# A change to a kernel

A Trainium2 kernel in raw Bass. Each change is traced through the code before it is run; then its result is given, and at the end why.

## The inputs

From the reference program:

~~~python
D_MODEL = 1024
BATCH = 1
SEQ = 256
DEPTH = 2
GRID_W = 64
CTX_LEN = 256
MIX_HALF = D_MODEL // 2
RET_HEADS = 4
RET_DV = MIX_HALF // RET_HEADS
RET_DK = RET_DV // 2
RET_DECAY_BASE = 5
GLA_HEADS = 4
GLA_DV = MIX_HALF // GLA_HEADS
GLA_DK = GLA_DV // 2
GLA_GATE_RANK = 16
GLA_GATE_TAU = 16.0
SCAN_CHUNK = 64
RET_QK = RET_HEADS * RET_DK
RET_V = RET_HEADS * RET_DV
GLA_QK = GLA_HEADS * GLA_DK
GLA_V = GLA_HEADS * GLA_DV
EVEN_SPLITS = (RET_QK, RET_QK, RET_V, RET_V, GLA_QK, GLA_QK, GLA_V, GLA_V, 2 * GLA_GATE_RANK)
EVEN_PROJ = 2 * RET_QK + 2 * RET_V + 2 * GLA_QK + 2 * GLA_V + 2 * GLA_GATE_RANK
ATT_HEAD_DIM = 64
ATT_Q_HEADS = D_MODEL // ATT_HEAD_DIM
ATT_GROUP = 4
ATT_KV_HEADS = ATT_Q_HEADS // ATT_GROUP
WINDOW = 128
ATT_BLOCK = 128
ATT_QW = ATT_Q_HEADS * ATT_HEAD_DIM
ATT_KVW = ATT_KV_HEADS * ATT_HEAD_DIM
ATT_PROJ = ATT_QW + 2 * ATT_KVW
ROPE_BASE = 10000.0
D_FF = 4 * D_MODEL
DEEPNORM_ALPHA = (2.0 * DEPTH) ** 0.25
LN_EPS = 1e-5
RMS_EPS = 1e-6
def setup_inputs(seed=0):
    out = dict(first_inputs(seed))
    for name, value in second_inputs(seed + 1).items():
        if name != "x":
            out[name + "_2"] = value
    return out
def setup_inputs(seed=0):
    import zlib
    import numpy as np
    out = dict(_drawn_inputs(seed))
    spreads = {}
    factors = {'ev_gla_gk_b': 8.0,
     'ev_gla_norm_g': 8.0,
     'od_sink': 8.0,
     'norm1_g_2': 4.004,
     'norm2_g_2': 7.382,
     'lb_logits_2': 7.178,
     'rec_out_g_2': 8.0,
     'q_norm_g_2': 8.0,
     'k_norm_g_2': 8.0,
     'idx_k_norm_g_2': 6.263,
     'idx_k_norm_b_2': 7.14,
     'attn_out_g_2': 8.0,
     'b_rg_2': 8.0,
     'b_re_2': 28.753}
    for name, (base, spread) in spreads.items():
        noise = np.random.default_rng([zlib.crc32(name.encode()), seed]).standard_normal(out[name].shape)
        drawn = base * np.exp(spread * noise) if base else spread * noise
        out[name] = __import__('jax').numpy.asarray(drawn.astype(out[name].dtype))
    for name, factor in factors.items():
        out[name] = (out[name] * factor).astype(out[name].dtype)
    return out
~~~

## The kernel

This version passes the check below. Parts that the changes do not touch are left out, as marked.

~~~python
from contextlib import ExitStack
import numpy as np
import concourse.bass as bass
from concourse import mybir
ALU = mybir.AluOpType
ACT = mybir.ActivationFunctionType
AX = mybir.AxisListType
F32 = mybir.dt.float32
I32 = mybir.dt.int32
P = 128
D = 1024
KC = D // P
T = 256
NT = 4
X0 = 2
# ... lines 16 to 18 left out
RMS_EPS = 1e-6
RING = 4
BANKS = 8
HD = 64
NEXP = 16
SLOTS = 64
# ... lines 25 to 35 left out
    at = 0
# ... lines 37 to 44 left out
LEVELS = [64, 32, 16, 8, 4, 2, 1]
# ... lines 46 to 84 left out
        same = (r // (2 * size)) == (t // (2 * size))
# ... lines 86 to 92 left out
    bucket = np.where(rel > 0, 16, 0) + np.where(n < 8, n, np.minimum(large, 15))
    hot = (bucket[None, :] == np.arange(NBUCKET)[:, None]).astype(np.float32)
    return {"const_main": c, "const_rope": rope, "const_levels": lv, "const_buckets": hot}
def _deal(chunks, counts):
# ... lines 97 to 107 stand in the diff
def vectors(l):
    return 2 if l < 2 else 1
def slot_of(i):
    return (i + 3) % RING
# ... lines 112 to 132 left out
def build(nc, I, out):
# ... lines 134 to 142 left out
    with ExitStack() as ctx:
# ... lines 144 to 147 left out
        psum = ctx.enter_context(nc.psum_tensor("psum", [P, BANKS, 512], F32))
        wring = sb("wring", [P, RING, KC, 512])
# ... lines 150 to 152 left out
        gate = sb("gate", [P, 2, D])
# ... lines 154 to 158 left out
        small = sb("small", [P, 592])
        slot_i = sb("slot_i", [P, 4], I32)
        table_i = sb("table_i", [P, 2 * SPILLS], I32)
        hT = wide[:, 0:KC * 512].rearrange("p (k n) -> p k n", k=KC)
        tmp = wide[:, KC * 512:]
        def cst(name, rows=P):
            a, b = CONST_COLS[name]
            return const[0:rows, a:b]
        ident = cst("ident")
        def region(base, at, *shape):
            n = int(np.prod(shape))
            v = base[:, at:at + n]
            if len(shape) == 1:
                return v
            names = "abcd"[:len(shape)]
            return v.rearrange(f"p ({' '.join(names)}) -> p {' '.join(names)}",
                               **{names[i]: shape[i] for i in range(1, len(shape))})
        CARRY = {(0, 1): 0, (0, 2): 1, (0, 3): 2, (1, 0): 3, (1, 3): 4, (1, 2): 5}
        qkT = region(big, 0, 8, 512)
# ... lines 178 to 196 stand in the diff
        ktok = region(lnb[:, :, :].rearrange("p a b -> p (a b)"), 0, 8, P)
        passing = region(lnb[:, :, :].rearrange("p a b -> p (a b)"), 1536, 512)
        gkw = region(gate[:, :, :].rearrange("p a b -> p (a b)"), 0, 512)
        la_ret = region(gate[:, :, :].rearrange("p a b -> p (a b)"), 512, 512)
        normg = region(gate[:, :, :].rearrange("p a b -> p (a b)"), 1024, P)
        theta = region(gate[:, :, :].rearrange("p a b -> p (a b)"), 1152, 8)
        dec = region(gate[:, :, :].rearrange("p a b -> p (a b)"), 1160, NT, 2, 4, 3)
        lrT = region(gate[:, :, :].rearrange("p a b -> p (a b)"), 1280, 512)
# ... lines 205 to 216 left out
        sinkb = region(small, 0, 16)
        mx1 = region(small, 16, 4)
        negm1 = region(small, 576, 2, 4)
        den1 = region(small, 24, 32)
        sexp1 = region(small, 584, 2, 4)
# ... lines 222 to 228 stand in the diff
        rsig = region(big, 3072, 4, T)
        rv = region(big, 4096, 2, 512)
        rg = region(big, 5120, 2, 512)
# ... lines 232 to 295 left out
        oh = region(lnb_flat, 1024, 2, 2, NEXP)
# ... lines 297 to 333 left out
        bank_full = sem("bank_full")
# ... lines 335 to 338 left out
        mix0_in = sem("mix0_in")
# ... lines 340 to 357 left out
        gkw_ready = sem("gkw_ready")
        laret_ready = sem("laret_ready")
        theta_exp = sem("theta_exp")
        zlog_ready = sem("zlog_ready")
        kd_ready = sem("kd_ready")
        carried_ready = sem("carried_ready")
        y_ready = sem("y_ready")
        mod_summed = sem("mod_summed")
        sq_ready = sem("sq_ready")
# ... lines 367 to 420 left out
        def full(name):
            return bank_no[name] + 1
        def bank(name):
            return psum[:, bank_no[name] % BANKS, :]
        def freed(name):
            return bank_freed[bank_no[name] % BANKS]
        def moved(name):
            return freed(name), bank_no[name] // BANKS + 1
        def bank_of(name, n):
            return bank(name).rearrange("p (a n) -> p a n", a=n)
# ... lines 431 to 434 left out
        def _(pe):
            count, uses = [0], [0]
            def claim(name):
                i = count[0]
                count[0] += 1
                assert name not in bank_no
                bank_no[name] = i
                if i >= BANKS:
                    pe.wait_ge(bank_freed[i % BANKS], i // BANKS)
                return psum[:, i % BANKS, :]
            def weights(key):
                i = load_no[key]
                pe.wait_ge(w_landed[slot_of(i)], 16 * (i // RING + 1))
                return wring[:, slot_of(i), :, :]
            def mm(o, a, b, first=True, last=True):
                return nc.tensor.matmul(o, a, b, start=first, stop=last)
# ... lines 451 to 468 left out
            def open_sums(chunk):
                if chunk is None:
                    return []
                l, m = chunk
                V = vectors(l)
                n = SUMMED.index(chunk)
                done = sum(vectors(x) for x, _ in SUMMED[:n + 1])
# ... lines 476 to 482 stand in the diff
                    last = mm(sums[k][0], sums[k][1], cst("ones"))
                    if k == len(sums) - 1:
                        last.then_inc(bank_full, 1)
            def gate_rows(l, half):
                pe.wait_ge(modc_ready, l + 2)
                for c in range(2):
                    for v in ((0, 1) if l == 0 else (1,)):
                        o = claim(f"gate{l}{half}{c}{v}")
                        for j in range(4):
                            col = modc[:, l, 24 * half + 16 + 4 * c + j, 1 - v:2 - v]
                            last = mm(o[:, j * P:(j + 1) * P], col.to_broadcast([P, P]), ident)
                        last.then_inc(bank_full, 1)
            def release(key):
                slot_free[load_no[key]] = (bank_full, count[0])
# ... lines 497 to 512 left out
            def features(name, w, f, lo, hi, chunk=None):
                sums = open_sums(chunk)
                o = claim(name)
                for k in range(KC):
                    take_sum(sums, k)
                    last = mm(o[:, 0:hi - lo], w[:, k, f * P:(f + 1) * P], hT[:, k, lo:hi], k == 0, k == KC - 1)
                last.then_inc(bank_full, 1)
            def tokens(name, w, t, width=512, at=0, chunk=None):
                sums = open_sums(chunk)
                o = claim(name)
                for k in range(KC):
                    take_sum(sums, k)
                    last = mm(o[:, 0:width], hT[:, k, t * P:(t + 1) * P], w[:, k, at:at + width], k == 0, k == KC - 1)
                last.then_inc(bank_full, 1)
            def out_project(l, y, tiles):
                for n, t in enumerate(tiles):
                    pe.wait_ge(*moved(f"yT{l}{t if l < 2 else n}0"))
                    pe.wait_ge(*moved(f"yT{l}{t if l < 2 else n}1"))
                    for c in range(2):
                        w = weights((f"out{l}", c))
                        o = claim(f"out{l}{c}{t}")
                        for k in range(KC):
                            last = mm(o, y[:, k, n * P:(n + 1) * P], w[:, k, :], k == 0, k == KC - 1)
                        last.then_inc(bank_full, 1)
                        if t == tiles[-1]:
                            release((f"out{l}", c))
            def turn_y(l, src, t, n):
                for b in range(2):
                    o = claim(f"yT{l}{t}{b}")
                    for j in range(4):
                        k = 4 * b + j
                        last = turn(o[:, j * P:(j + 1) * P], src[:, n, k * P:(k + 1) * P])
                    last.then_inc(bank_full, 1)
            def mlp(l, tiles):
                lo = 0
# ... lines 548 to 553 left out
                for half in range(2):
                    outs = [claim(f"down{l}{half}{t}") for t in tiles]
# ... lines 556 to 571 left out
            o = claim("cols")
            turn(o[:, 0:96], rows1[0:96, :])
            turn(o[:, 96:192], rows2[0:96, :]).then_inc(bank_full, 1)
            pe.wait_ge(csilu_ready, 1)
            mod_rows()
# ... lines 577 to 599 stand in the diff
                    for hp in range(2):
                        a = src[:, dr * 256 + hp * P:dr * 256 + (hp + 1) * P]
                        last = mm(o[:, (2 * dr + hp) * P:(2 * dr + hp + 1) * P], a, cst(cum))
                last.then_inc(bank_full, 1)
                o = claim(f"dec{name}")
                for dr, (cum, dc) in enumerate((("cum_f", "dec_f"), ("cum_b", "dec_b"))):
                    for hp in range(2):
# ... lines 607 to 631 stand in the diff
                    pe.wait_ge(*moved(f"ktok{t}{dr}"))
                for dr in range(2):
                    if (dr, t) in ((0, 3), (1, 2)):
                        continue
                    o = claim(f"kv{t}{dr}")
                    for hp in range(4):
                        for j in range(2):
                            last = mm(o[j * HD:(j + 1) * HD, hp * P:(hp + 1) * P],
# ... lines 640 to 674 stand in the diff
            wait_h("mlp0")
            mlp(0, range(4))
            pe.wait_ge(x_ready, 8)
# ... lines 678 to 695 left out
            for b in range(5):
# ... lines 697 to 699 left out
                src = q_raw[:, 2 * b:2 * b + 2, :] if b < 4 else k_raw
                mm(o, cst("perm"), src).then_inc(bank_full, 1)
# ... lines 702 to 704 left out
            def window_logits(i, g):
                for a in range(4):
# ... lines 707 to 712 left out
                    mm(o[:, far:far + P], ident, cst(f"win{i}"), False, True).then_inc(bank_full, 1)
# ... lines 714 to 929 left out
            def add_late(i):
                pe.wait_ge(ysb_ready, i + 1)
                for t in range(2):
                    for n in range(2):
                        rows = slice(n * SLOTS, (n + 1) * SLOTS)
# ... lines 935 to 953 left out
        def _(sp):
            sp.dma_start(const[:, :], I["const_main"]).then_inc(consts_in, 16)
            for rows, at, src in ((rows1, 40, I["b_mod"][0:1]), (rows1, 88, I["lb_logits_2"]),
                                  (rows2, 0, I["b_mod"][1:2]), (rows2, 48, I["b_ada_2"][0:1])):
                n = src.shape[0] * src.shape[1] // P
                sp.dma_start(rows[at:at + n, :], rows_of(src)).then_inc(rows_in, 16)
            def source(key):
# ... lines 961 to 968 left out
                if name.startswith("up"):
                    return I["mlp_w1"][l][:, c * 512:(c + 1) * 512]
                if name.startswith("down"):
# ... lines 972 to 977 stand in the diff
                    sp.wait_ge(*slot_free[i - RING])
                src = source(key)
                sp.dma_start(wring[:, slot_of(i), :, 0:src.shape[1]],
                             src.rearrange("(k p) n -> p k n", p=P)).then_inc(w_landed[slot_of(i)], 16)
            def load_up(e):
# ... lines 983 to 987 left out
                for w, src in enumerate((I["w1_2"], I["w3_2"])):
                    sp.dma_start(w13_ring[e % 2][:, w], src[0, e].rearrange("(k p) n -> p k n", p=P)).then_inc(w13_in[e % 2], 16)
            def load_down(e):
                if e < 2:
                    sp.wait_ge(bank_full, full("yT211"))
# ... lines 993 to 1030 left out
        def _(pool):
            steps = [0]
            def step(ins):
                steps[0] += 1
                ins.then_inc(pool_step, 1)
                pool.wait_ge(pool_step, steps[0])
            step(nc.gpsimd.memset(gkw[0:33, :], 0.0))
            nc.gpsimd.memset(lrT[32:33, :], 1.0).then_inc(gkw_ready, 1)
            pool.dma_start(gkw[0:16, 0:256], I["ev_gla_gk_w"][0, 0]).then_inc(mix0_in, 16)
            pool.dma_start(gkw[16:32, 256:512], I["ev_gla_gk_w"][0, 1]).then_inc(mix0_in, 16)
            pool.dma_start(gkw[32:33, :], I["ev_gla_gk_b"].rearrange("a b c -> a (b c)")).then_inc(mix0_in, 16)
            pool.dma_start(normg, I["ev_gla_norm_g"].to_broadcast([P, P])).then_inc(mix0_in, 16)
            pool.dma_start(theta, I["ev_ret_theta"].rearrange("a b c -> a (b c)").to_broadcast([P, 8])).then_inc(mix0_in, 16)
            pool.dma_start(sinkb, I["od_sink"].to_broadcast([P, 16])).then_inc(sink_in, 16)
            pool.wait_ge(gkw_ready, 1)
            step(nc.gpsimd.memset(half_neg, -0.5))
            roots = [0]
            def inverse_roots(aps):
                for a in aps:
                    roots[0] += 1
                    pool.wait_ge(rate_ready, roots[0])
                    nc.gpsimd.tensor_tensor(a, a, half_neg[:, 0:a.shape[1]], ALU.pow).then_inc(rate_done, 1)
            def norm_vectors(n, s, v):
                pool.wait_ge(s, v)
                l, j = n // 2, n % 2
# ... lines 1056 to 1062 stand in the diff
            nc.gpsimd.memset(tmp[:, 0:D], 0.0).then_inc(blank_ready, 1)
            pool.wait_ge(blank_ready, 1)
            pool.dma_start(x_slots.rearrange("(g p) n -> p g n", p=P),
                           tmp[:, 0:D].unsqueeze(1).to_broadcast([P, GROUPS, D])).then_inc(blank_out, 16)
            pool.dma_start(y_slots[(NEXP - LATE) * SLOTS:NEXP * SLOTS, :], tmp[:, 0:D]).then_inc(blank_out, 16)
# ... lines 1068 to 1081 left out
            ):
                pool.dma_start(dst, src).then_inc(l2_in, 16)
# ... lines 1084 to 1092 left out
            for n in range(len(LEVELS) + 1):
                pool.wait_ge(edec_ready, n + 1)
                if n > 1:
                    pool.wait_ge(bank_full, full(f"lev{n - 2}1"))
# ... lines 1097 to 1100 left out
            pool.wait_ge(bank_full, full("t261"))
# ... lines 1102 to 1147 left out
        def _(act):
            steps = [0]
            def step(ins):
                steps[0] += 1
                ins.then_inc(act_step, 1)
                act.wait_ge(act_step, steps[0])
            counts = {}
            def signal(ins, s):
                counts[s.name] = counts.get(s.name, 0) + 1
                ins.then_inc(s, 1)
                act.wait_ge(s, counts[s.name])
            def free(ins, name):
                ins.then_inc(freed(name), 1)
                act.wait_ge(*moved(name))
            def f(o, a, func, **kw):
                return nc.scalar.activation(o, a, func, **kw)
# ... lines 1164 to 1172 left out
            act.wait_ge(mix0_in, 80)
            step(f(theta, theta, ACT.Exp))
            signal(f(theta, theta, ACT.Ln, scale=-1.0, bias=1.0), theta_exp)
            def modulate(stage):
# ... lines 1177 to 1180 left out
                for b in range(0, 8 if wide else 4, 2):
                    n = f"xT{stage}{b}"
                    act.wait_ge(bank_full, full(n))
# ... lines 1184 to 1188 left out
            def move(name, dst, src=None, func=ACT.Copy, **kw):
                act.wait_ge(bank_full, full(name))
                free(f(dst, bank(name) if src is None else src, func, **kw), name)
            def turned(l, t, n):
                dst = (yT, yT1, yT2)[l]
                for b in range(2):
                    name = f"yT{l}{t}{b}"
                    act.wait_ge(bank_full, full(name))
                    move(name, dst[:, 4 * b:4 * b + 4, n * P:(n + 1) * P], bank(name).rearrange("p (b n) -> p b n", b=4))
            def mods(chunk):
                if chunk is not None:
                    l, m = chunk
                    V = vectors(l)
                    move(f"mod{l}_{m}", modc[:, l, 4 * m:4 * m + 4, 0:V],
                         bank(f"mod{l}_{m}")[:, 0:4 * V].rearrange("p (f v) -> p f v", v=V))
            def gates(l, half):
                for c in range(2):
                    for v in ((0, 1) if l == 0 else (1,)):
                        move(f"gate{l}{half}{c}{v}", gate[:, v, c * 512:(c + 1) * 512])
            def relus(l, n):
                for i in range(32):
                    mods(due(f"up{l}", i // 4, i % 4))
                    act.wait_ge(bank_full, full(f"up{l}{i}"))
                    signal(f(h1T[:, i, 0:n], bank(f"up{l}{i}")[:, 0:n], ACT.Relu), relu_ready)
# ... lines 1213 to 1227 stand in the diff
                f(dst[:, 0], src, ACT.Exp)
                free(f(dst[:, 1], src, ACT.Exp, scale=-1.0), f"cum{name}")
                act.wait_ge(bank_full, full(f"dec{name}"))
                src = bank(f"dec{name}")[:, 0:12].rearrange("p (d h c) -> p d h c", d=2, h=2)
                for t in (range(NT) if name == "ret" else (name,)):
# ... lines 1233 to 1238 stand in the diff
            for t in range(NT):
                step(f(las[t], las[t], ACT.Exp, scale=-1.0))
            for t in range(NT):
                signal(f(las[t], las[t], ACT.Ln, bias=1.0), zlog_ready)
            def gated_decays(t):
# ... lines 1244 to 1275 stand in the diff
            modulate("mix1")
            for p in range(2):
                for b in range(2):
                    move(f"q1{p}{b}", q_raw[:, 4 * p + 2 * b:4 * p + 2 * b + 2, :], bank_of(f"q1{p}{b}", 2))
            for p in range(2):
                act.wait_ge(bank_full, full(f"k1{p}"))
                f(kT[:, p, 0:T], bank(f"k1{p}")[:, 0:T], ACT.Copy)
                move(f"k1{p}", k_raw[:, p, :], bank(f"k1{p}")[:, T:2 * T])
            for i in range(2):
                for g in range(4):
                    n = 4 * i + g
                    act.wait_ge(negm_ready, n + 1)
                    if n > 0:
                        act.wait_ge(bank_full, full(f"eT1{(n - 1) // 4}{(n - 1) % 4}3"))
                    for a in range(4):
                        name = f"lg1{i}{g}{a}"
                        act.wait_ge(bank_full, full(name))
                        signal(f(e1[:, a, :], bank(name), ACT.Exp, scale=HD ** -0.5, bias=negm1[:, n % 2, a:a + 1],
                          accum_out=den1[:, 4 * n + a:4 * n + a + 1]), e_ready)
                        act.wait_ge(e_ready, 4 * n + a + 1)
                        act.sem_inc(freed(name), 1)
                    signal(f(sexp1[:, n % 2, :], sexp1[:, n % 2, :], ACT.Exp), sexp_ready)
                    if n > 0:
                        act.wait_ge(bank_full, full(f"o1{(n - 1) // 4}{(n - 1) % 4}"))
# ... lines 1300 to 1330 left out
            for i in range(2):
                act.wait_ge(neg2_ready, i + 1)
                for h in range(8):
                    signal(f(logits[i][:, h, :], logits[i][:, h, :], ACT.Exp, bias=neg2[:, i, h:h + 1],
                      accum_out=den2[:, i, h:h + 1]), e2_ready)
# ... lines 1336 to 1366 left out
            for t in range(2):
                act.wait_ge(final_ready, t + 1)
                act.dma_start(out[0, t * P:(t + 1) * P, :], xres[:, X0 + t, :]).then_inc(out_done, 16)
            act.wait_ge(out_done, 32)
        @block.vector
        def _(dve):
            steps = [0]
            v_ = nc.vector
            def step(ins):
                steps[0] += 1
                ins.then_inc(dve_step, 1)
                dve.wait_ge(dve_step, steps[0])
            counts = {}
            def signal(ins, s):
                counts[s.name] = counts.get(s.name, 0) + 1
                ins.then_inc(s, 1)
                dve.wait_ge(s, counts[s.name])
            def free(ins, name):
                ins.then_inc(freed(name), 1)
                dve.wait_ge(*moved(name))
            def root(ins, rate):
                ins.then_inc(rate_ready, 1)
                rates.append(rate)
                dve.wait_ge(rate_done, len(rates))
            def ready(name):
                dve.wait_ge(bank_full, full(name))
                return bank(name)
            def move(name, dst, src=None):
                ready(name)
                free(v_.tensor_copy(dst, bank(name) if src is None else src), name)
            def mods(l, c0, c1):
                V = 2 if l < 2 else 1
                for c in range(c0, c1):
                    o = ready(f"mod{l}_{c}")[:, 0:4 * V].rearrange("p (f v) -> p f v", v=V)
                    free(v_.tensor_copy(modc[:, l, 4 * c:4 * c + 4, 0:V], o), f"mod{l}_{c}")
            def sum_mods(name, c, j):
                for l, m in BESIDE[name][c][j:j + 1]:
                    V = vectors(l)
                    n = SUMMED.index((l, m))
                    i = load_no[(f"mod{l}", m)]
                    dve.wait_ge(w_landed[slot_of(i)], 16 * (i // RING + 1))
                    if n >= 2:
# ... lines 1409 to 1415 stand in the diff
                                ins = v_.tensor_scalar(acc, w, by, None, ALU.mult)
                            else:
                                dve.wait_ge(dve_step, steps[0] - (V - 1))
                                ins = v_.scalar_tensor_tensor(acc, w, by, acc, ALU.mult, ALU.add)
# ... lines 1420 to 1426 left out
            def finish_mod(l, c0, c1):
                V = 2 if l < 2 else 1
# ... lines 1429 to 1432 left out
                ins = v_.tensor_tensor(raw, raw, cols[:, at + 4 * c0:at + 4 * c1].unsqueeze(2)
                                       .to_broadcast([P, 4 * (c1 - c0), V]), ALU.add)
                for half in ((0,) if c1 == 4 else (1,) if c0 == 4 else (0, 1)):
# ... lines 1436 to 1438 left out
                    if l == 2:
                        step(ins)
                        gain = cols[:, 24 + 8 * half:32 + 8 * half].unsqueeze(2)
                        ins = v_.tensor_tensor(scales, scales, gain, ALU.mult)
# ... lines 1443 to 1512 left out
            finish_mod(0, 0, 4)
            modulate("mix0")
            dve.wait_ge(theta_exp, 1)
            for dr in range(2):
                last = v_.tensor_scalar(la_ret[:, dr * 256:(dr + 1) * 256].rearrange("p (h d) -> p h d", h=4),
# ... lines 1518 to 1531 stand in the diff
            def enter(dr, t):
                signal(v_.tensor_tensor(heads(carried[:, CARRY[(dr, t)], :]), heads(carried[:, roll[dr], :]),
                                 decay_of(t, dr, 0), ALU.mult), carried_ready)
                carried_no[0] += 1
                dve.wait_ge(carried_ready, carried_no[0])
            def added(dr, t, slot):
                name = f"kv{t}{dr}"
                dst = carried[:, slot, :] if slot is not None else passing
# ... lines 1540 to 1546 left out
            def states(t):
# ... lines 1548 to 1567 left out
            def log_gates(t):
                z = ready(f"z{t}")
                dve.wait_ge(zlog_ready, t + 1)
# ... lines 1571 to 1576 stand in the diff
                for i in range(4):
                    dve.wait_ge(*moved(f"qk0{c}{i}"))
# ... lines 1579 to 1626 stand in the diff
            mlp(0, range(NT))
            modulate("mix1")
            for t in range(NT):
                move(f"v1{t}", v1[:, t, :], bank(f"v1{t}")[:, 0:T])
# ... lines 1631 to 1633 left out
            for b in range(5):
                o = ready(f"rot{b}")
                src = q_raw[:, 2 * b:2 * b + 2, :] if b < 4 else k_raw
                dst = qT[:, 2 * b:2 * b + 2, :] if b < 4 else kT[:, :, T:2 * T]
# ... lines 1638 to 1656 left out
            for i in range(2):
                for g in range(4):
# ... lines 1659 to 1661 left out
                    if n > 0:
                        dve.wait_ge(bank_full, full(f"o1{(n - 1) // 4}{(n - 1) % 4}"))
# ... lines 1664 to 1966 left out
def kernel(**inputs):
# ... lines 1968 to 1973 left out
    for name, a in {**{n: inputs[n] for n in _INS}, **shape_constants()}.items():
        a = _np.ascontiguousarray(a)
        arrays[f"in_{name}"] = a
        aps[name] = nc.dram_tensor(f"in_{name}", a.shape, _mybir.dt.from_np(a.dtype), kind="ExternalInput").ap()
# ... lines 1978 to 1981 left out
~~~

## The check

Each version is built for the chip and then run in the instruction-level simulator with its race detector on. The run must end, and the outputs must be finite and agree with the reference within bounds. A version can fail by a data race, a semaphore race, a deadlock, NaN or inf, wrong values, a read of memory that it has not written, or a refusal by the build. The simulator fills memory that was never written with NaN and refuses most reads of bytes that still belong to an earlier tile.

## Change 1, to the kernel above

~~~diff
--- before.py
+++ after.py
@@ -97,11 +97,14 @@
     chunks = list(chunks)
     return [[chunks.pop(0) for _ in range(n)] for n in counts]
 BESIDE = {
-    "ev_in": _deal([(0, c) for c in range(4, 12)], (1, 2, 1, 2, 1, 1, 0)),
+    "ev_in": _deal([(0, c) for c in range(4, 12)], (2, 2, 1, 1, 0, 2, 0)),
     "up0": _deal([(1, c) for c in range(12)] + [(2, c) for c in range(2)], (2, 2, 2, 2, 2, 2, 2, 0)),
     "up1": _deal([(2, c) for c in range(2, 12)], (2, 1, 1, 2, 1, 2, 1, 0)),
 }
 SUMMED = [m for name in ("ev_in", "up0", "up1") for group in BESIDE[name] for m in group]
+EV_ORDER = (0, 3, 6, 1, 4, 2, 5)
+EV_TAKES = {(1, 0): (0, 4), (1, 2): (0, 5), (2, 0): (0, 6), (2, 1): (0, 7), (3, 2): (0, 8), (4, 2): (0, 9),
+            (6, 0): (0, 10), (6, 2): (0, 11)}
 def due(name, c, f):
     group = BESIDE[name][c - 1] if c > 0 else []
     return group[f // 2] if f in (0, 2) and f // 2 < len(group) else None
@@ -178,19 +181,20 @@
         vtok = region(big, 4096, NT, D)
         gtok = region(big, 8192, NT, D)
         qd = region(big, 12288, 8, 512)
-        kd = hT
+        kd = qkT
         yT = region(big, 0, KC, 512)
         h1T = region(big, 0, 32, 512)
         rows1 = region(big, 0, P)
         rows2 = region(big, P, P)
         exp_ret = region(tmp, 0, 2, 4, P)
         exp_gla = region(tmp, 1024, 2, 4, P)
-        amask = region(tmp, 0, 8, P)
-        sq = region(tmp, 1024, 4, P)
+        amask = (region(tmp, 0, 8, P), region(gate[:, :, :].rearrange("p a b -> p (a b)"), 0, 8, P))
         sqb = region(tmp, 1536, 512)
         la = region(tmp, 2048, 512)
         modrow = region(tmp, 0, 4, 512)
-        modsum = region(tmp, 2560, 2, 2, 512)
+        modsums = region(tmp, 2560, 2, 2, 512)
+        def modsum(n, v):
+            return gtok[:, 2 * (n % 2) + v, 512:D] if SUMMED[n][0] == 0 else modsums[:, n % 2, v, :]
         carried = region(tmp, 2560, 6, 512)
         las = (carried[:, CARRY[(0, 1)], :], carried[:, CARRY[(1, 0)], :], carried[:, CARRY[(0, 2)], :], la)
         roll = {0: CARRY[(0, 3)], 1: CARRY[(1, 2)]}
@@ -222,7 +226,7 @@
         lnstat = region(small, 64, 2, 6)
         lnagg = region(small, 76, 2)
         lnr = region(small, 78, 1)
-        hsum = region(small, 80, 8)
+        hsum = region(small, 80, 2, 8)
         rqT = region(big, 0, 4, T)
         rkT = region(big, 1024, 4, T)
         rb = region(big, 2048, 4, T)
@@ -476,7 +480,7 @@
                 slot_free[load_no[(f"mod{l}", m)]] = (mod_summed, done)
                 pe.wait_ge(mod_summed, done)
                 o = claim(f"mod{l}_{m}")
-                return [(o[:, f * V + v:f * V + v + 1], modsum[:, n % 2, v, f * P:(f + 1) * P])
+                return [(o[:, f * V + v:f * V + v + 1], modsum(n, v)[:, f * P:(f + 1) * P])
                         for f in range(4) for v in range(V)]
             def take_sum(sums, k):
                 if k < len(sums):
@@ -577,23 +581,6 @@
             pe.wait_ge(x_in, 32)
             turn_x("mix0", xres, range(4))
             wait_h("mix0")
-            for c in range(7):
-                w = weights(("ev_in", c))
-                if c in (0, 3):
-                    for f in range(4):
-                        features(f"qk0{c}{f}", w, f, 0, 512, due("ev_in", c, f))
-                elif c < 6:
-                    for t in range(NT):
-                        tokens(f"vg0{c}{t}", w, t, chunk=due("ev_in", c, t))
-                else:
-                    sums = open_sums(due("ev_in", c, 0))
-                    o = claim("lr0")
-                    for k in range(KC):
-                        take_sum(sums, k)
-                        last = mm(o[0:32, :], w[:, k, 0:32], hT[:, k, :], k == 0, k == KC - 1)
-                    last.then_inc(bank_full, 1)
-                release(("ev_in", c))
-            pe.wait_ge(laret_ready, 1)
             def decays(name, src):
                 o = claim(f"cum{name}")
                 for dr, (cum, dc) in enumerate((("cum_f", "dec_f"), ("cum_b", "dec_b"))):
@@ -607,25 +594,23 @@
                         a = src[:, dr * 256 + hp * P:dr * 256 + (hp + 1) * P]
                         last = mm(o[:, (2 * dr + hp) * 3:(2 * dr + hp + 1) * 3], a, cst(dc))
                 last.then_inc(bank_full, 1)
-            decays("ret", la_ret)
-            pe.wait_ge(*moved("lr0"))
-            pe.wait_ge(gkw_ready, 1)
-            for t in range(NT):
-                o = claim(f"z{t}")
-                mm(o, lrT[0:33, t * P:(t + 1) * P], gkw[0:33, :]).then_inc(bank_full, 1)
+            def gates_z():
+                pe.wait_ge(*moved("lr0"))
+                pe.wait_ge(gkw_ready, 1)
+                for t in range(NT):
+                    o = claim(f"z{t}")
+                    mm(o, lrT[0:33, t * P:(t + 1) * P], gkw[0:33, :]).then_inc(bank_full, 1)
             def gated_decays(t):
                 pe.wait_ge(*moved(f"z{t}"))
                 decays(t, las[t])
-            gated_decays(0)
-            for t in range(NT):
-                if t + 1 < NT:
-                    gated_decays(t + 1)
+            def turn_keys(t):
                 pe.wait_ge(kd_ready, t + 1)
                 for dr in range(2):
                     o = claim(f"ktok{t}{dr}")
                     for hp in range(4):
                         last = turn(o[:, hp * P:(hp + 1) * P], kd[:, 4 * dr + hp, t * P:(t + 1) * P])
                     last.then_inc(bank_full, 1)
+            def key_values(t):
                 pe.wait_ge(*moved(f"vg01{t}"))
                 pe.wait_ge(*moved(f"vg04{t}"))
                 for dr in range(2):
@@ -640,35 +625,85 @@
                                       ktok[:, 4 * dr + hp, j * HD:(j + 1) * HD],
                                       vtok[:, t, (2 * hp + j) * P:(2 * hp + j + 1) * P])
                     last.then_inc(bank_full, 1)
-            pe.wait_ge(carried_ready, 6)
-            for t in range(NT):
-                for half in range(2):
-                    for dr in range(2):
-                        o = claim(f"sc{t}{half}{dr}")
-                        for hp in range(4):
-                            h, j = hp, half
+            def scores(t):
+                pe.wait_ge(kd_ready, t + 1)
+                for dr in range(2):
+                    outs = [claim(f"sc{t}{half}{dr}") for half in range(2)]
+                    for hp in range(4):
+                        for j in range(2):
                             ks = kd[j * HD:(j + 1) * HD, 4 * dr + hp, t * P:(t + 1) * P]
                             qs = qd[j * HD:(j + 1) * HD, 4 * dr + hp, t * P:(t + 1) * P]
-                            last = mm(o[:, h * P:(h + 1) * P], ks, qs)
-                        last.then_inc(bank_full, 1)
+                            last = mm(outs[j][:, hp * P:(hp + 1) * P], ks, qs)
+                            if hp == 3:
+                                last.then_inc(bank_full, 1)
+            def outputs(t):
                 for half in range(2):
                     pe.wait_ge(*moved(f"sc{t}{half}1"))
-                    o = claim(f"o{t}{half}")
-                    for hp in range(4):
-                        h, j = hp, half
-                        oh = o[:, h * P:(h + 1) * P]
-                        seeds = [s for s in (0, 1) if (s, t) != (0, 0) and (s, t) != (1, 1)]
-                        mm(oh, amask[:, 4 * half + h, :], vtok[:, t, (2 * hp + j) * P:(2 * hp + j + 1) * P], True, False)
-                        for s in seeds:
-                            last = mm(oh, qd[j * HD:(j + 1) * HD, 4 * s + hp, t * P:(t + 1) * P],
-                                      carried[j * HD:(j + 1) * HD, CARRY[(s, t)], hp * P:(hp + 1) * P],
-                                      False, s == seeds[-1])
+                pe.wait_ge(carried_ready, 6)
+                outs = [claim(f"o{t}{half}") for half in range(2)]
+                seeds = [s for s in (0, 1) if (s, t) != (0, 0) and (s, t) != (1, 1)]
+                lo, hi = slice(0, HD), slice(HD, P)
+                for hp in range(4):
+                    for j, rows in ((0, lo), (1, hi), (1, lo), (0, hi)):
+                        mm(outs[j][:, hp * P:(hp + 1) * P], amask[t % 2][rows, 4 * j + hp, :],
+                           vtok[rows, t, (2 * hp + j) * P:(2 * hp + j + 1) * P], rows == (lo, hi)[j], False)
+                    for s in seeds:
+                        for j, rows in ((0, lo), (1, hi)):
+                            last = mm(outs[j][:, hp * P:(hp + 1) * P], qd[rows, 4 * s + hp, t * P:(t + 1) * P],
+                                      carried[rows, CARRY[(s, t)], hp * P:(hp + 1) * P], False, s == seeds[-1])
+                            if s == seeds[-1] and hp == 3:
+                                last.then_inc(bank_full, 1)
+            def take_alone(chunk):
+                sums = open_sums(chunk)
+                for k in range(len(sums)):
+                    take_sum(sums, k)
+            for n, c in enumerate(EV_ORDER):
+                w = weights(("ev_in", n))
+                if n < 2:
+                    for f in range(4):
+                        features(f"qk0{c}{f}", w, f, 0, 512, EV_TAKES.get((n, f)))
+                    if n == 1:
+                        pe.wait_ge(laret_ready, 1)
+                        decays("ret", la_ret)
+                elif n == 2:
+                    sums = open_sums(EV_TAKES[(2, 0)])
+                    o = claim("lr0")
+                    for k in range(KC):
+                        take_sum(sums, k)
+                        last = mm(o[0:32, :], w[:, k, 0:32], hT[:, k, :], k == 0, k == KC - 1)
                     last.then_inc(bank_full, 1)
+                else:
+                    for t in range(NT):
+                        tokens(f"vg0{c}{t}", w, t, chunk=EV_TAKES.get((n, t)))
+                        if t == NT - 1:
+                            release(("ev_in", n))
+                        if (n, t) == (3, 0):
+                            take_alone(EV_TAKES[(2, 1)])
+                            gates_z()
+                        if (n, t) in ((3, 2), (3, 3), (4, 0), (4, 1)):
+                            gated_decays(((3, 2), (3, 3), (4, 0), (4, 1)).index((n, t)))
+                        if n == 5:
+                            if t > 0:
+                                key_values(t - 1)
+                            turn_keys(t)
+                        if (n, t) == (6, 0):
+                            key_values(3)
+                        if (n, t) == (6, 2):
+                            scores(0)
+                if n < 3:
+                    release(("ev_in", n))
             for t in range(NT):
+                if t + 1 < NT:
+                    scores(t + 1)
+                outputs(t)
+            for t in range(NT):
+                if t == 1:
+                    gate_rows(0, 0)
                 pe.wait_ge(y_ready, 2 * (t + 1))
                 turn_y(0, gtok, t, t)
-            gate_rows(0, 0)
-            out_project(0, yT, range(NT))
+                if t > 0:
+                    out_project(0, yT, (t - 1,))
+            out_project(0, yT, (NT - 1,))
             pe.wait_ge(x_ready, 4)
             turn_x("mlp0", xres, range(4))
             gate_rows(0, 1)
@@ -972,6 +1007,8 @@
                     half, g = c // 4, c % 4
                     return I["mlp_w2"][l][g * D:(g + 1) * D, half * 512:(half + 1) * 512]
                 m = {"ev_in": I["ev_w_in"], "od_qkv": I["od_w_qkv"], "w_in": I["w_in_2"]}[name][0]
+                if name == "ev_in":
+                    c = EV_ORDER[c]
                 return m[:, c * 512:min((c + 1) * 512, m.shape[1])]
             for i, key in enumerate(STREAM):
                 if i >= RING:
@@ -1056,7 +1093,7 @@
                 pool.dma_start(lnb[:, 0, :], I["ln_g"][l, j:j + 1, :].to_broadcast([P, D])).then_inc(ln_in, 16)
                 pool.dma_start(lnb[:, 1, :], I["ln_b"][l, j:j + 1, :].to_broadcast([P, D])).then_inc(ln_in, 16)
             norm_vectors(0, carried_ready, 6)
-            inverse_roots([hsum] * 4)
+            inverse_roots([hsum[:, t % 2, :] for t in range(NT)])
             inverse_roots([lnr] * 4)
             norm_vectors(1, x_ready, 4)
             inverse_roots([lnr] * 4)
@@ -1213,15 +1250,13 @@
             for c in range(4):
                 move(f"modrow{c}", modrow[0:2, c, :], bank(f"modrow{c}")[0:2, :])
             modulate("mix0")
-            for c in range(7):
+            for n in range(2):
+                c = EV_ORDER[n]
                 for i in range(4):
-                    mods(due("ev_in", c, i))
-                    if c in (0, 3):
-                        blk = (0 if c == 0 else 2) + (i if i < 2 else i + 2)
-                        scaled = (i >= 2) if c == 0 else (i < 2)
-                        move(f"qk0{c}{i}", qkT[:, blk, :], func=ACT.Copy, scale=HD ** -0.5 if scaled else 1.0)
-                    elif c in (2, 5):
-                        move(f"vg0{c}{i}", gtok[:, i, (c // 3) * 512:(c // 3 + 1) * 512], func=ACT.Silu)
+                    mods(EV_TAKES.get((n, i)))
+                    blk = (0 if c == 0 else 2) + (i if i < 2 else i + 2)
+                    scaled = (i >= 2) if c == 0 else (i < 2)
+                    move(f"qk0{c}{i}", qkT[:, blk, :], func=ACT.Copy, scale=HD ** -0.5 if scaled else 1.0)
             def decays(name, dst, kind):
                 act.wait_ge(bank_full, full(f"cum{name}"))
                 src = bank(f"cum{name}").rearrange("p (a n) -> p a n", a=4)
@@ -1233,6 +1268,8 @@
                     last = f(dec[:, t, :, 2 * kind:2 * kind + 2, :], src, ACT.Exp)
                 free(last, f"dec{name}")
             decays("ret", exp_ret, 0)
+            for i in range(2):
+                mods(EV_TAKES[(2, i)])
             for t in range(NT):
                 act.wait_ge(bank_full, full(f"z{t}"))
                 step(f(las[t], bank(f"z{t}"), ACT.Abs))
@@ -1244,32 +1281,48 @@
                 if t > 0:
                     act.wait_ge(kd_ready, t)
                 decays(t, exp_gla, 1)
-            gated_decays(0)
-            for t in range(NT):
-                if t + 1 < NT:
-                    gated_decays(t + 1)
+            def output_gate(c, t):
+                move(f"vg0{c}{t}", gtok[:, t, (c // 3) * 512:(c // 3 + 1) * 512], func=ACT.Silu)
+            def keys_turned(t):
                 for dr in range(2):
                     name = f"ktok{t}{dr}"
                     if t > 0:
                         act.wait_ge(bank_full, full(f"kv{t - 1}{0 if t == 3 else 1}"))
                     move(name, ktok[:, 4 * dr:4 * dr + 4, :], bank_of(name, 4))
             def forward_scores(t):
+                if t > 1:
+                    act.wait_ge(bank_full, full(f"o{t - 2}1"))
                 for half in range(2):
-                    if t > 0:
-                        act.wait_ge(bank_full, full(f"o{t - 1}{half}"))
-                    move(f"sc{t}{half}0", amask[:, 4 * half:4 * half + 4, :], bank_of(f"sc{t}{half}0", 4))
-            forward_scores(0)
+                    move(f"sc{t}{half}0", amask[t % 2][:, 4 * half:4 * half + 4, :], bank_of(f"sc{t}{half}0", 4))
+            def squares(t):
+                if t > 1:
+                    act.wait_ge(y_ready, 2 * (t - 1))
+                for half in range(2):
+                    act.wait_ge(bank_full, full(f"o{t}{half}"))
+                    for hp in range(4):
+                        last = f(sqb[:, 0:P], bank(f"o{t}{half}")[:, hp * P:(hp + 1) * P], ACT.Square,
+                                 accum_out=hsum[:, t % 2, 4 * half + hp:4 * half + hp + 1])
+                last.then_inc(sq_ready, 1)
+            mods(EV_TAKES[(3, 2)])
+            for t in range(NT):
+                gated_decays(t)
+            mods(EV_TAKES[(4, 2)])
+            for t in range(NT):
+                output_gate(2, t)
+                keys_turned(t)
+            for t in range(NT):
+                mods(EV_TAKES.get((6, t)))
+                output_gate(5, t)
+                if t == 2:
+                    forward_scores(0)
             for t in range(NT):
                 if t + 1 < NT:
                     forward_scores(t + 1)
-                for half in range(2):
-                    if t > 0:
-                        act.wait_ge(y_ready, 2 * (t - 1) + half + 1)
-                    act.wait_ge(bank_full, full(f"o{t}{half}"))
-                    signal(f((sqb, la)[half], bank(f"o{t}{half}"), ACT.Square), sq_ready)
+                squares(t)
             for t in range(NT):
+                if t == 1:
+                    gates(0, 0)
                 turned(0, t, t)
-            gates(0, 0)
             modulate("mlp0")
             gates(0, 1)
             relus(0, 512)
@@ -1409,7 +1462,7 @@
                         dve.wait_ge(bank_full, full("mod%d_%d" % SUMMED[n - 2]))
                     for k in range(KC):
                         for v in range(V):
-                            acc, w = modsum[:, n % 2, v, :], wring[:, slot_of(i), k, :]
+                            acc, w = modsum(n, v), wring[:, slot_of(i), k, :]
                             at = (8 * v if l < 2 else 16) + k
                             by = csilu[:, at:at + 1]
                             if k == 0:
@@ -1518,14 +1571,14 @@
                                         theta[:, 4 * dr:4 * dr + 4].unsqueeze(2).to_broadcast([P, 4, HD]),
                                         16.0, None, ALU.mult)
             signal(last, laret_ready)
-            for c in range(6):
-                for t in range(NT):
-                    if c in (1, 4):
-                        move(f"vg0{c}{t}", vtok[:, t, (c // 3) * 512:(c // 3 + 1) * 512])
-                    if t % 2 == 1:
-                        sum_mods("ev_in", c, t // 2)
+            for c, j in ((0, 0), (0, 1), (1, 0), (1, 1)):
+                sum_mods("ev_in", c, j)
             dve.wait_ge(mix0_in, 80)
             free(v_.tensor_copy(lrT[0:32, :], ready("lr0")[0:32, :]), "lr0")
+            sum_mods("ev_in", 2, 0)
+            def keep_v(c, t):
+                move(f"vg0{c}{t}", vtok[:, t, (c // 3) * 512:(c // 3 + 1) * 512])
+            keep_v(1, 0)
             heads = lambda a: a.rearrange("p (h n) -> p h n", h=4)
             def decay_of(t, dr, which):
                 return dec[:, t, dr, :, which:which + 1].to_broadcast([P, 4, P])
@@ -1571,6 +1624,7 @@
                 free(v_.scalar_tensor_tensor(las[t], z, 0.0, las[t], ALU.min, ALU.subtract), f"z{t}")
             for t in range(NT):
                 log_gates(t)
+            keep_v(1, 1)
             dve.wait_ge(*moved("cumret"))
             dve.wait_ge(*moved("decret"))
             for c in (0, 3):
@@ -1579,48 +1633,59 @@
             def decayed(t):
                 dve.wait_ge(*moved(f"cum{t}"))
                 ts = slice(t * P, (t + 1) * P)
-                for kind, ex in ((0, exp_ret), (1, exp_gla)):
-                    for dst, blk, sign in ((qd, 0, 0), (kd, 4, 1)):
-                        src = qkT[:, blk + 2 * kind:blk + 2 * kind + 2, ts]
-                        for dr in range(2):
-                            last = v_.tensor_tensor(dst[:, 4 * dr + 2 * kind:4 * dr + 2 * kind + 2, ts], src,
-                                                    ex[:, sign, 2 * dr:2 * dr + 2, :], ALU.mult)
+                for dst, blk, sign, dr in ((qd, 0, 0, 0), (qd, 0, 0, 1), (kd, 4, 1, 0), (kd, 4, 1, 1)):
+                    for kind, ex in ((0, exp_ret), (1, exp_gla)):
+                        last = v_.tensor_tensor(dst[:, 4 * dr + 2 * kind:4 * dr + 2 * kind + 2, ts],
+                                                qkT[:, blk + 2 * kind:blk + 2 * kind + 2, ts],
+                                                ex[:, sign, 2 * dr:2 * dr + 2, :], ALU.mult)
+                    if (blk, dr) in ((0, 1), (4, 0)):
+                        step(last)
                 signal(last, kd_ready)
             decayed(0)
-            for t in range(NT):
-                if t + 1 < NT:
-                    decayed(t + 1)
-                states(t)
+            keep_v(1, 2)
+            keep_v(1, 3)
+            sum_mods("ev_in", 3, 0)
+            for t in range(1, NT):
+                decayed(t)
+                keep_v(4, t - 1)
+            keep_v(4, 3)
+            sum_mods("ev_in", 5, 0)
+            states(0)
+            states(1)
+            sum_mods("ev_in", 5, 1)
+            states(2)
+            states(3)
             def keep(name, dst, mask, n=4):
                 ready(name)
                 free(v_.copy_predicated(dst, mask.bitcast(I32).unsqueeze(1).to_broadcast([P, n, P]),
                                    bank_of(name, n)), name)
-            dve.wait_ge(mix0_in, 80)
-            finish_mod(0, 4, 12)
-            for c in (2, 5):
-                for t in range(NT):
-                    dve.wait_ge(*moved(f"vg0{c}{t}"))
             def backward_scores(t):
                 for half in range(2):
                     dve.wait_ge(*moved(f"sc{t}{half}0"))
-                    keep(f"sc{t}{half}1", amask[:, 4 * half:4 * half + 4, :], cst("win1"))
+                    keep(f"sc{t}{half}1", amask[t % 2][:, 4 * half:4 * half + 4, :], cst("win1"))
+            def gains(t):
+                dve.wait_ge(*moved(f"vg05{t}"))
+                g3 = gtok[:, t, 512:D].rearrange("p (h d) -> p h d", h=4)
+                step(v_.tensor_tensor(g3, g3, normg.unsqueeze(1).to_broadcast([P, 4, P]), ALU.mult))
+            for t in range(3):
+                gains(t)
             backward_scores(0)
+            gains(3)
+            finish_mod(0, 4, 12)
             for t in range(NT):
                 if t + 1 < NT:
                     backward_scores(t + 1)
+                dve.wait_ge(sq_ready, t + 1)
+                rate = hsum[:, t % 2, :]
+                root(v_.tensor_scalar(rate, rate, 1.0 / P, RMS_EPS, ALU.mult, ALU.add), rate)
                 for half in range(2):
-                    dve.wait_ge(sq_ready, 2 * t + half + 1)
-                    step(v_.tensor_reduce(hsum[:, 4 * half:4 * half + 4],
-                                          (sqb, la)[half].rearrange("p (h d) -> p h d", h=4), AX.X, ALU.add))
-                root(v_.tensor_scalar(hsum, hsum, 1.0 / P, RMS_EPS, ALU.mult, ALU.add), hsum)
-                for half in range(2):
-                    o = ready(f"o{t}{half}").rearrange("p (h d) -> p h d", h=4)
-                    rate = hsum[:, 4 * half:4 * half + 4].unsqueeze(2).to_broadcast([P, 4, P])
-                    free(v_.tensor_tensor(sq, o, rate, ALU.mult), f"o{t}{half}")
-                    dve.wait_ge(*moved(f"o{t}{half}"))
-                    step(v_.tensor_tensor(sq[:, 2:4], sq[:, 2:4], normg.unsqueeze(1).to_broadcast([P, 2, P]), ALU.mult))
-                    gs = gtok[:, t, :].rearrange("p (h j d) -> p h j d", j=2, d=P)[:, :, half, :]
-                    signal(v_.tensor_tensor(gs, gs, sq, ALU.mult), y_ready)
+                    o = ready(f"o{t}{half}")
+                    for hp in range(4):
+                        gs = gtok[:, t, (2 * hp + half) * P:(2 * hp + half + 1) * P]
+                        last = v_.scalar_tensor_tensor(gs, o[:, hp * P:(hp + 1) * P], rate[:, 4 * half + hp:4 * half + hp + 1],
+                                                       gs, ALU.mult, ALU.mult)
+                    free(last, f"o{t}{half}")
+                    dve.sem_inc(y_ready, 1)
             for t in range(NT):
                 residual_norm(0, "out", t)
             modulate("mlp0")
~~~

### Trace

1. The diff, in order.
- `BESIDE["ev_in"]` is re-dealt; `EV_ORDER` and `EV_TAKES` are new.
- `kd` moves from `hT` onto `qkT`. `amask` becomes two buffers (tmp 0..1023, gate 0..1023). `sq` goes. `modsum` becomes a function that uses `gtok[:, :, 512:D]` for layer 0.
- `hsum` grows from 8 to 16 columns (small 80..95).
- `open_sums` calls `modsum(n, v)`.
- PE: the ev_in loop is rebuilt with decays, keys, key-values and scores inside it. `outputs` uses half-row matmuls. `out_project` is called once per tile. `gate_rows(0, 0)` moves to t == 1.
- SP: the `ev_in` column goes through `EV_ORDER`.
- Pool: `inverse_roots` takes alternating `hsum` halves.
- ACT: new order, `squares` with `accum_out`, `gates(0, 0)` at t == 1.
- DVE: new order, in-place `decayed`, `gains`, fused y, `dve.sem_inc(y_ready, 1)`.

2. Chunk deal. Counts 2,2,1,1,0,2,0 give groups [4,5],[6,7],[8],[9],[],[10,11],[]. DVE sums (0,0),(0,1),(1,0),(1,1),(2,0),(3,0),(5,0),(5,1), which is 4..11 in order. `EV_TAKES` makes PE take 4 at (1,0), 5 at (1,2), 6 at (2,0), 7 alone, 8 at (3,2), 9 at (4,2), 10 at (6,0), 11 at (6,2). ACT's `mods` calls follow the same order. This closes.

3. Layer-0 `modsum` in `gtok`. Does ACT's second gate overwrite an unread sum? Chunk 10 is n = 6, tiles 0 and 1; its eight sums go out within the k loop of `vg050`, before that bank's increment. ACT writes tile 0 only after `full("vg050")`. Chunk 11 is n = 7, tiles 2 and 3, taken inside `vg052`; ACT writes tile 2 after `full("vg052")`. Closed.

4. `kd = qkT`, written in place. For a tile, both `qd` directions read blocks 0..3, then `step(last)` waits. `kd` dr 0 writes blocks 0..3 from 4..7, and a second `step` waits. `kd` dr 1 writes blocks 4..7 over exactly the elements it reads. Each tile touches only its own columns `ts`. Before this, `dve.wait_ge(*moved(f"qk0{c}{i}"))` covers ACT's writes. It holds.

5. Is there a ring deadlock over the eight banks? Count from `mod0_6` = 0: lr0 1, vg010 2, mod0_7 3, z 4..7, vg011 8, mod0_8 9, vg012 10, cum0/dec0 11/12, vg013 13, cum1/dec1 14/15. Then n = 4 is c = 4: vg040 16, cum2/dec2 17/18, vg041 19, cum3/dec3 20/21, mod0_9 22, vg042 23, vg043 24.
Claim 24 needs vg040 freed by `keep_v(4, 0)`, after `decayed(1)`, which needs cum1 moved by ACT, which needs `kd_ready` 1. ACT's `gated_decays(3)` needs `kd_ready` 3, from `decayed(2)`, after `keep_v(4, 0)`; its bank 16 is already full. No cycle here.

6. Middle of the keys. At n = 5 PE issues vg020, ktok0, vg021, kv0, ktok1, and so on; ACT goes `output_gate(2, t)`, `keys_turned(t)` in that order, and `keys_turned(1)` waits for kv01, which PE issues before ktok1. DVE reaches `states(0)` after `sum_mods("ev_in", 5, 0)`, which waits only for `full(mod0_8)` and its weights. The body of `states` is left out; nothing printed blocks it.

7. Score and output banks: sc0 0..3, vg053 4, sc1 5..8, o0 9..10, sc2 11..14, o1 15..16, sc3 17..20. Claim 17 needs o00 freed by the DVE y for tile 0, which needs `squares(0)` and `backward_scores(1)`; both use banks full by then. Increments within a pair come j = 0 then j = 1, matching claim order. Closed.

8. Buffers `amask`, `sqb`, `hsum`. `forward_scores(0)` overwrites `exp_ret`; sc000 follows `turn_keys(3)`, whose `kd_ready` 4 wait precedes it on PE, so every `decayed` has finished. `forward_scores(2)` waits for o01 before reusing half 0. `amask[1]` covers `gkw` and `la_ret`, whose PE reads precede sc1. `squares(2)` waits `y_ready` 2 before reusing `hsum` half 0. What lies at small 88..95 under other names is left out.

9. Does `gates(0, 0)` destroy `amask[1]` or `normg`? PE issues `gate0000` after all outputs and after `y_ready` 2; every `gains` precedes that. Closed.

10. y signalling. `free(last, ...)` waits for the last product's completion, and VectorE is strict FIFO, so the trailing `sem_inc` runs after the data. Operands of the product are one PSUM tensor, one SBUF tensor and a [P, 1] scalar, which is legal. The gain is applied to columns 512..1023, the GLA heads, as the old `sq[:, 2:4]` was.

11. Row tiles in `outputs`. For one hp, bank outs[1] gets `(1, hi)` then `(1, lo)`. Could these overlap in one bank? The Trainium skill (PSUM) says TensorE writes from different row tiles into the same bank and quadrant can collide and that software must separate them. No wait stands between them; only queue order does, and the skill (TensorE) says matmuls start and end in program order, without saying they do not overlap. This stays open as a possible bank conflict; whether the detector models it is not settled by the code.

12. The per-tile projection. The unchanged function has `for n, t in enumerate(tiles):` and reads `y[:, k, n * P:(n + 1) * P]`. Formerly the call was `out_project(0, yT, range(NT))`, so n = t. Now the calls are `out_project(0, yT, (t - 1,))` and `out_project(0, yT, (NT - 1,))`.
- First trip, tiles (0,): n = 0, t = 0, columns 0..127, correct.
- Middle, tiles (1,): n = 0, t = 1. It waits `yT010` and `yT011`, claims `out001`, and reads columns 0..127.
- Last, tiles (3,): n = 0, t = 3, columns 0..127 again.
ACT's `turned(0, t, t)` places tile t at columns t*128..t*128+127. Can another line shift the view? The argument is plain `yT` in every call. So `out0c1`, `out0c2` and `out0c3` hold tile 0's mixer output.

13. Consequence. The bytes read are initialised and ordered: `moved("yT00*")` was waited for in the first call. So no NaN or unwritten read follows. `residual_norm(0, "out", t)` adds tile 0's projection, gated, to tiles 1..3. The kernel's result comes from `xres[:, X0 + t, :]`, tiles 2 and 3, so both output tiles are built on another tile's retention and GLA output.

14. Release. Each call releases `("out0", c)`, and the last assignment of `slot_free` wins, so the slot outlives the last use.

15. Weighing. The column error of step 12 is certain on every schedule and reaches all output rows; the values stay finite. The row-tile overlap of step 11 is only possible, and would be reported earlier if the simulator counts it. Build, ring and semaphores hold as printed. The forecast is a run that ends with finite but wrong outputs.

Verdict before the run: it gives wrong values (chance of passing: 4 in 100).

### Result

The version failed with a data race.

~~~text
PsumBankConflict: PSUM bank conflict (core 0): PE WRITE(psum) and the earlier PE WRITE(psum) both use PSUM bank 7, partitions 0-31, and nothing orders them: the earlier instruction is PE instruction #504 and engine PE is only synchronized with PE instructions through #478. PSUM collision: two Tensor Engine matmuls from different row tiles (stationary operands at SBUF partitions 64 and 0, tiling mode 64x128) write the same PSUM bank quadrant (partitions 0-127 and 0-127) without ordering. The PE array runs different row tiles of one tiling mode concurrently; on trn2 this is NRT error 1004 (PSUM_COLLISION) at 4 or more fp32 columns per matmul and silently wrong sums at 1-2 columns.
Prior Instruction I-702 :  PE Matmult out=[dt.float32@psum_set+3584:[[4096, 128], [1, 128]]] in=[dt.float32@big_set+1052800:[[16384, 64], [1, 128]], dt.float32@wide_set+627200:[[9728, 64], [1, 128]]] start_tensor_calc=True stop_tensor_calc=False tile_size=(64, 128) tile_position=(64, 0) 
Current Instruction I-703 :  PE Matmult out=[dt.float32@psum_set+3584:[[4096, 128], [1, 128]]] in=[dt.float32@big_set+4224:[[16384, 64], [1, 128]], dt.float32@wide_set+4608:[[9728, 64], [1, 128]]] start_tensor_calc=False stop_tensor_calc=False tile_size=(64, 128) tile_position=(0, 0) 
~~~

## Why change 1 failed

Another version passed the same check. Against the failing version (the hunks that bear on the fault; 3 others are left out):

~~~diff
--- before.py
+++ after.py
@@ -529,7 +529,8 @@
                     last = mm(o[:, 0:width], hT[:, k, t * P:(t + 1) * P], w[:, k, at:at + width], k == 0, k == KC - 1)
                 last.then_inc(bank_full, 1)
             def out_project(l, y, tiles):
-                for n, t in enumerate(tiles):
+                for t in tiles:
+                    n = t if l == 0 else t - X0
                     pe.wait_ge(*moved(f"yT{l}{t if l < 2 else n}0"))
                     pe.wait_ge(*moved(f"yT{l}{t if l < 2 else n}1"))
                     for c in range(2):
@@ -644,9 +645,9 @@
                 seeds = [s for s in (0, 1) if (s, t) != (0, 0) and (s, t) != (1, 1)]
                 lo, hi = slice(0, HD), slice(HD, P)
                 for hp in range(4):
-                    for j, rows in ((0, lo), (1, hi), (1, lo), (0, hi)):
-                        mm(outs[j][:, hp * P:(hp + 1) * P], amask[t % 2][rows, 4 * j + hp, :],
-                           vtok[rows, t, (2 * hp + j) * P:(2 * hp + j + 1) * P], rows == (lo, hi)[j], False)
+                    for j in range(2):
+                        mm(outs[j][:, hp * P:(hp + 1) * P], amask[t % 2][:, 4 * j + hp, :],
+                           vtok[:, t, (2 * hp + j) * P:(2 * hp + j + 1) * P], True, False)
                     for s in seeds:
                         for j, rows in ((0, lo), (1, hi)):
                             last = mm(outs[j][:, hp * P:(hp + 1) * P], qd[rows, 4 * s + hp, t * P:(t + 1) * P],
~~~

The fault is in `outputs`. Each product of `amask` and `vtok` was split into two half-row matmuls, issued as `for j, rows in ((0, lo), (1, hi), (1, lo), (0, hi)):`, both halves adding into `outs[j][:, hp * P:(hp + 1) * P]`.

The message fits t = 0, hp = 0, j = 1. I-702 is `(1, hi)`: tile_position (64, 0), start True. I-703 is `(1, lo)`: tile_position (0, 0), start False. Its `big_set+4224` is 4096 + 128, and its `wide_set+4608` is 4096 + 4 * 128. Both write offset 3584 = 7 * 512, so bank 7. No wait stands between them; PE is synchronized only through #478.

The deciding rule is in the message and on the Trainium skill's PSUM page: different row tiles of one tiling mode must not write one bank quadrant at once, and software must order them. The second hunk shown uses all 128 rows in one matmul per product; the seeds then keep one row half per bank. That removes the cause. The earlier passing kernel also used full-height `amask` products.

A run on a chip would be harmed: that page measures error 1004 from 4 columns up, and 128 are written here. This kernel was not run on one.

The trace in hindsight. Step 11 went wrong. It found the exact pair, "`(1, hi)` then `(1, lo)`", and then left it open as "a possible bank conflict", which step 15 weakened to "only possible". It noted that in-order start and end do not rule out overlap, but missed that the TensorE page it cited describes row tiles running concurrently, starting about 4 ns apart. The PSUM page goes further than "can collide": it records a measured error 1004. Adjacent instructions, halves 0..63 and 64..127, one bank and no wait made the conflict plain before the run. Step 15 then ranked it below a fault that could only show in values after the run.

The column fault of step 12 follows from the code, though this run did not reach it (not run). The passing version does not have it: the first hunk shown sets `n = t if l == 0 else t - X0`.

Step 10 holds: the wait inside `free` orders `dve.sem_inc(y_ready, 1)` after the last product, and FIFO order covers the products before it; FIFO order alone would not be enough. Step 8 named `sqb` but never tested its successive writes.

To carry over. When a change splits a matmul's contraction into row halves, list for each PSUM bank the row tiles that write it back to back; two different row tiles of one tiling mode in one bank quadrant with no wait or explicit drain between them are a conflict, whatever their queue order.
